# A change to a kernel

A Trainium2 kernel in raw Bass. Each change is traced through the code before it is run; then its result is given, and at the end why.

## The inputs

From the reference program:

~~~python
D_MODEL = 1024
BATCH = 1
SEQ = 256
DEPTH = 2
DEC_BATCH = 1
DEC_SEQ = 256
PAST_LEN = 128
SSD_EXPAND = 2
D_INNER = SSD_EXPAND * D_MODEL
SSD_HEAD_DIM = 64
SSD_HEADS = D_INNER // SSD_HEAD_DIM
SSD_GROUPS = 8
SSD_STATE = 128
SSD_CHUNK = 128
D_CONV = 5
GN = SSD_GROUPS * SSD_STATE
CONV_DIM = D_INNER + 2 * GN
ATTN_HEAD_DIM = 64
HEADS_PER_GROUP = 8
DILATION_GROUPS = ((128, 1), (512, 4), (2048, 16))
ATTN_HEADS = HEADS_PER_GROUP * len(DILATION_GROUPS)
ATTN_WIDTH = ATTN_HEADS * ATTN_HEAD_DIM
ATTN_OUT_WIDTH = HEADS_PER_GROUP * ATTN_HEAD_DIM
REL_BUCKETS = 32
REL_MAX_DISTANCE = 1024
PEER_HEADS = 8
PEER_N_KEYS = 128
PEER_EXPERTS = PEER_N_KEYS * PEER_N_KEYS
PEER_KEY_DIM = 256
PEER_HALF = PEER_KEY_DIM // 2
PEER_TOPK = 16
PEER_TOKEN_BLOCK = 128
RMS_EPS = 1e-6
OFF_XBC = D_INNER
OFF_DT = OFF_XBC + CONV_DIM
OFF_Q = OFF_DT + 2 * SSD_HEADS
OFF_K = OFF_Q + ATTN_WIDTH
OFF_V = OFF_K + ATTN_WIDTH
OFF_GATE = OFF_V + ATTN_WIDTH
_drawn_inputs = setup_inputs
def setup_inputs(seed: int = 0) -> dict:
    key = jax.random.key(seed)
    ks = jax.random.split(key, 24)
    f32 = jnp.float32
    nrm = lambda k, shape, scale: jax.random.normal(k, shape, f32) * scale
    dt0 = jnp.exp(jax.random.uniform(ks[7], (DEPTH, 2, SSD_HEADS), f32, np.log(1e-3), np.log(1e-1)))
    return {
        'x_prompt': nrm(ks[0], (BATCH, SEQ, D_MODEL), 1.0),
        'x_sample': nrm(ks[1], (DEC_BATCH, DEC_SEQ, D_MODEL), 1.0),
        'rel_bias': nrm(ks[2], (REL_BUCKETS, ATTN_HEADS), 0.5),
        'norm1_w': 1.0 + nrm(ks[3], (DEPTH, D_MODEL), 0.05),
        'w_in': nrm(ks[4], (DEPTH, D_MODEL, IN_COLS), D_MODEL ** -0.5),
        'conv_w': nrm(ks[5], (DEPTH, D_CONV, CONV_DIM), D_CONV ** -0.5),
        'conv_b': nrm(ks[6], (DEPTH, CONV_DIM), 0.01),
        'A_log': jnp.log(jax.random.uniform(ks[8], (DEPTH, 2, SSD_HEADS), f32, 1.0, 16.0)),
        'dt_bias': dt0 + jnp.log(-jnp.expm1(-dt0)),
        'D_skip': 1.0 + nrm(ks[9], (DEPTH, SSD_HEADS), 0.1),
        'ssd_norm_w': 1.0 + nrm(ks[10], (DEPTH, D_INNER), 0.05),
        'w_ssd_out': nrm(ks[11], (DEPTH, D_INNER, D_MODEL), D_INNER ** -0.5),
        'w_attn_out': nrm(ks[12], (DEPTH, ATTN_OUT_WIDTH, D_MODEL), ATTN_OUT_WIDTH ** -0.5),
        'w_out': nrm(ks[13], (DEPTH, D_MODEL, D_MODEL), D_MODEL ** -0.5),
        'norm2_w': 1.0 + nrm(ks[14], (DEPTH, D_MODEL), 0.05),
        'w_query': nrm(ks[15], (DEPTH, D_MODEL, PEER_HEADS * PEER_KEY_DIM), D_MODEL ** -0.5),
        'sub_keys': nrm(ks[16], (DEPTH, 2, PEER_N_KEYS, PEER_HALF), PEER_HALF ** -0.5),
        'expert_u': nrm(ks[17], (DEPTH, PEER_EXPERTS, D_MODEL), D_MODEL ** -0.5),
        'expert_v': nrm(ks[18], (DEPTH, PEER_EXPERTS, D_MODEL), PEER_HEADS ** -0.5),
        'final_norm_w': 1.0 + nrm(ks[19], (D_MODEL,), 0.05),
    }
def setup_inputs(seed=0):
    import zlib
    import numpy as np
    out = dict(_drawn_inputs(seed))
    spreads = {}
    factors = {}
    for name, (base, spread) in spreads.items():
        noise = np.random.default_rng([zlib.crc32(name.encode()), seed]).standard_normal(out[name].shape)
        drawn = base * np.exp(spread * noise) if base else spread * noise
        out[name] = __import__('jax').numpy.asarray(drawn.astype(out[name].dtype))
    for name, factor in factors.items():
        out[name] = (out[name] * factor).astype(out[name].dtype)
    return out
~~~

## The kernel

This version passes the check below. Parts that the changes do not touch are left out, as marked.

~~~python
from contextlib import ExitStack
import numpy as np
import concourse.bass as bass
from concourse import mybir
F32 = mybir.dt.float32
BF16 = mybir.dt.bfloat16
U32 = mybir.dt.uint32
U16 = mybir.dt.uint16
ALU = mybir.AluOpType
ACT = mybir.ActivationFunctionType
AX = mybir.AxisListType.X
P = 128
D = 1024
KD = D // P
SEQ = 256
# ... lines 16 to 20 left out
GROUPS = 8
RH = 4
HD = 64
SSD_HEADS = 32
# ... lines 25 to 27 left out
NG = 3
# ... lines 29 to 47 left out
NEG = -1e30
# ... lines 49 to 62 left out
DIAGS = 5
# ... lines 64 to 97 left out
def place(name, i=0, f=0.0):
    return AT[name] + EACH[name] * (i + f)
# ... lines 100 to 111 left out
PW_DTB = PW_CONV + GROUPS * 32
# ... lines 113 to 116 left out
C_ID, C_LE, C_GE, C_ONE, C_MF, C_MB, C_I16 = 0, 128, 256, 384, 512, 640, 768
CW = C_I16 + 16
RW = 2 * SEQ
BW = SEQ + P
# ... lines 121 to 127 left out
def constants():
# ... lines 129 to 134 left out
    c[:, C_MF:C_MF + P] = np.where(i[None, :] >= i[:, None], 0.0, NEG)
    c[:, C_MB:C_MB + P] = np.where(i[None, :] <= i[:, None], 0.0, NEG)
    c[:, C_I16:C_I16 + 16] = np.arange(16)
    return c
def bias_constants():
    d = np.arange(RW) - (SEQ - 1)
    hot = (t5_bucket(d)[None, :] == np.arange(REL_BUCKETS)[:, None]).astype(np.float32)
    mask = np.full((NG * 8, RW), NEG, np.float32)
    for g, (win, dil) in enumerate(WINDOWS):
        ok = (d % dil == 0) & (np.abs(d // dil) <= (win // 2) // dil)
        mask[g * 8:(g + 1) * 8, ok] = 0.0
    out = np.zeros((56, RW), np.float32)
    out[0:32] = hot
    out[32:56] = mask
# ... lines 149 to 151 left out
        self.sem, self.per_pass = sem, per_pass
    def at(self, m, n):
        return m * self.per_pass + n
def spread(ap, axis, n):
    s = ap.unsqueeze(axis)
    shape = list(s.shape)
    shape[axis] = n
    return s.broadcast_to(shape)
# ... lines 160 to 167 left out
def build(nc, x_prompt, x_sample, consts, biases, rel, par, w_ssd, w_att, w_mrg, w_out, w_qry, w_uv,
          w_n2, w_final, y_prompt, y_sample):
    with ExitStack() as ctx:
        def sb(name, shape, dt=F32):
            return ctx.enter_context(nc.sbuf_tensor(name, shape, dt))
        def sem(name):
# ... lines 174 to 180 stand in the diff
        sums = ctx.enter_context(nc.psum_tensor("sums", [P, 2, 512], F32))
        def pb(i, n=512):
            return banks[:, i, 0:n]
        def pb2(i):
# ... lines 185 to 191 left out
        cst = sb("cst", [P, CW])
# ... lines 193 to 206 left out
        ident = cst[:, C_ID:C_ID + P]
        le = cst[:, C_LE:C_LE + P]
        ge = cst[:, C_GE:C_GE + P]
        ones = cst[:, C_ONE:C_ONE + P]
        WORDS = 10768
        arena = sb("arena", [P, WORDS])
        used = [0]
        def cut(*shape, dt=F32):
            n = 1
            for s in shape:
                n *= s
            words = n if dt in (F32, U32) else (n + 1) // 2
            o = used[0]
            used[0] += words
            assert used[0] <= WORDS, used[0]
            v = arena[:, o:o + words]
            if dt is not F32:
                v = v.bitcast(dt)
            if len(shape) > 1:
                names = " ".join(f"d{i}" for i in range(len(shape)))
                v = v.rearrange(f"p ({names}) -> p {names}", **{f"d{i}": s for i, s in enumerate(shape)})
            return v
        xn = [cut(D) for _ in range(2)]
        used[0] = 0
        sc = cut(2, 2 * PH * P)
        junk = cut(D)
        n2b = cut(D)
        after_n = used[0]
# ... lines 235 to 241 stand in the diff
        E = cut(RH, 6 * P)
        Eb = E.rearrange("p r (k c) -> p r k c", c=P)
        cxb1 = [cut(SEQ) for _ in range(2)]
        late_room = used[0]
        zs1 = cut(2, SEQ)
        y3 = cut(2, SEQ)
        sq = cut(2, SEQ)
        sqsum = cut(2, SEQ)
        while_heads = used[0]
        CBs = cut(2 * SEQ)
        cxa = [cut(SEQ) for _ in range(2)]
        cxb = [[cut(SEQ) for _ in range(2)], cxb1]
        zs = [cut(2, SEQ), zs1]
        spare = used[0]
# ... lines 256 to 262 stand in the diff
        qk = [cut(SEQ) for _ in range(6)]
        vtok = cut(2, 3 * P)
        Pm = cut(4, 3 * SEQ)
        PTt = [cut(6 * SEQ) for _ in range(2)]
        mx, nm, den, rden = (cut(4) for _ in range(4))
        assert used[0] >= while_heads
        BM = cut(6, BW)
        used[0] = 0
        mT = cut(8, SEQ)
        sg = [[cut(SEQ) for _ in range(2)] for _ in range(2)]
        t1, t2 = cut(SEQ), cut(SEQ)
        def routing_room(whole):
            at = [0]
            def part(*shape, dt=F32):
# ... lines 277 to 282 left out
                v = v if dt is F32 else v.bitcast(dt)
# ... lines 284 to 286 left out
                return v.rearrange(f"p ({names}) -> p {names}", **{f"d{i}": s for i, s in enumerate(shape)})
# ... lines 288 to 294 left out
        used[0] = while_heads
        v16x16 = [cut(4 * SLOTS_T), late_keys[:, :]]
        work = [cut(4 * SLOTS_T), late_keys[:, :]]
# ... lines 298 to 303 left out
        used[0] = spare
        ij = cut(2, SLOTS_T, dt=BF16)
        Ge = cut(PH, TOPK)
        gsum = cut(PH)
        grec = cut(PH)
        qT = [yT[:, n, :] for n in range(2 * PH)]
        used[0] = 0
        fin = [cut(D) for _ in range(2)]
        used[0] = 4 * D
        fjunk = cut(D)
        wfin = cut(D)
        w_in = [sem(f"w_in{j}") for j in range(RING)]
        unit = count("unit", NU)
# ... lines 317 to 319 left out
        n_ss, n_ms, n_sqrt, n_rs, n_xn, n_xn1, n_tr, hT_ok = (count(n, k) for n, k in (
            ("n_ss", 4), ("n_ms", 2), ("n_sqrt", 2), ("n_rs", 2), ("n_xn", 2), ("n_xn1", 2), ("n_tr", 8), ("hT_ok", 8)))
        dt_mm, dt_ax, dt_u, dt_w, dt_ln, dt_a, dt_c, dt_l, dt_cs, dt_T = (count(n, k) for n, k in (
# ... lines 323 to 330 stand in the diff
            ("sq_ok", 1), ("y_ok", 2), ("sq_sum", 1)))
        r_mm, r_ms, r_sq, r_ok = (count(n, 1) for n in ("r_mm", "r_ms", "r_sq", "r_ok"))
        bm_in = count("bm_in", 16 * 4)
        p_ev, vt_mm, vt_ok, s_mm, s_v, s_nm, p_x, p_r, p_f, t_mm, t_ev, o_mm, o_ok = (count(n, 4 * k) for n, k in (
            ("p_ev", 6), ("vt_mm", 1), ("vt_ok", 2), ("s_mm", 4), ("s_v", 4), ("s_nm", 4), ("p_x", 4), ("p_r", 1),
            ("p_f", 4), ("t_mm", 6), ("t_ev", 6), ("o_mm", 1), ("o_ok", 1)))
        sg_ok, m_v, mT_ok = count("sg_ok", 16), count("m_v", 24), count("mT_ok", 8)
        out_mm, x_mid, n2_in = count("out_mm", 1), count("x_mid", 2), count("n2_in", 16)
        q_ev, q_s, q_sv = count("q_ev", 16), count("q_s", PH), count("q_sv", PH)
        k_v, i_ok, s_d, s_e, s_v2 = (sem(n) for n in ("k_v", "i_ok", "s_d", "s_e", "s_v2"))
        xn_ok = count("xn_ok", 2)
        g_in = [sem(f"g_in{n}") for n in range(NB)]
        u_done, g_ge, g_w, d_ok, v_pe, v_dve = (sem(n) for n in ("u_done", "g_ge", "g_w", "d_ok", "v_pe", "v_dve"))
        x_add = count("x_add", 2)
# ... lines 345 to 361 left out
        def _(sp):
            sp.dma_start(cst[:, :], consts).then_inc(cst_in, 16)
# ... lines 364 to 366 left out
            def load(m, u):
# ... lines 368 to 374 left out
                src = {"ssd": lambda: w_ssd[l, i, j], "att": lambda: w_att[l, i, j], "mrg": lambda: w_mrg[l, i, j],
                       "out": lambda: w_out[l, j], "qry": lambda: w_qry[l, j]}[name]()
                cols = 512 if name == "mrg" and j == 4 else UNIT
                sp.dma_start(ring_of(u)[:, 0:cols], src[:, 0:cols]).then_inc(w_in[s], 16)
            for m in range(PASSES):
                for n, u in enumerate(UNITS):
# ... lines 381 to 384 left out
            for s, dst in enumerate((y_prompt, y_sample)):
# ... lines 386 to 392 left out
        def _(pool):
# ... lines 394 to 396 left out
            for hp in range(4):
                for j in range(2):
                    src = bass.AP(tensor=r_dram.tensor, offset=(2 * hp + j) * RW + P - 1, ap=[[8 * RW, NG], [-1, P], [1, BW]])
# ... lines 400 to 420 stand in the diff
                pool.wait_ge(m_ok.sem, m_ok.at(m, 2 * GROUPS))
                pool.wait_ge(bias_out, 16 * 8)
                bias_tiles(0)
# ... lines 424 to 441 left out
            def tick(p, k):
                n = p * SLOTS_P + k
                if n == 0:
                    for first in range(AHEAD):
                        gather(first)
# ... lines 447 to 455 left out
        def _(pe):
# ... lines 457 to 459 left out
            def project(m, name, i, j, out, rhs, start=True, stop=True, k0=0, n=KD):
                w = ring_of((name, i, j))
                loaded(pe, m, (name, i, j))
                for k in range(n):
                    mm = pe.matmul(out, w[:, k * P:(k + 1) * P], rhs[:, k0 + k, :], start=start and k == 0,
                                   stop=stop and k == n - 1)
                mm.then_inc(unit.sem, 1)
            def mixer(m):
                def norm(w):
                    for t in range(2):
# ... lines 470 to 473 left out
                        for half in range(2):
                            for k in range(4):
                                kk = 4 * half + k
                                mm = pe.transpose(pb(2 * t + half)[:, k * P:(k + 1) * P], xn[t][:, kk * P:(kk + 1) * P], ident)
                            mm.then_inc(n_tr.sem, 1)
# ... lines 479 to 486 left out
                for t in range(2):
                    for k in range(KD):
                        mm = pe.matmul(pb(4)[:, t * 64:(t + 1) * 64], hT[:, k, t * P:(t + 1) * P],
                                       pr[:, PW_WDT + 64 * k:PW_WDT + 64 * (k + 1)], start=(k == 0), stop=(k == KD - 1))
                mm.then_inc(dt_mm.sem, 1)
                def decay_sums():
                    pe.wait_ge(dt_a.sem, dt_a.at(m, 1))
                    for d, tri in ((0, le), (1, ge)):
                        first, second = (0, 1) if d == 0 else (1, 0)
                        cols = slice(32 * d, 32 * d + 32)
                        for t, parts in ((first, [(tri, first)]), (second, [(ones, first), (tri, second)])):
                            for n, (tile, src) in enumerate(parts):
                                pe.matmul(pb(4)[:, t * 64 + 32 * d:t * 64 + 32 * d + 32], tile, da[:, src, cols],
                                          start=(n == 0), stop=(n == len(parts) - 1))
                    for d, tri in ((0, le), (1, ge)):
                        first, second = (0, 1) if d == 0 else (1, 0)
                        cols = slice(32 * d, 32 * d + 32)
                        for t, parts in ((first, [(tri, first)]), (second, [(ones, first), (tri, second)])):
                            for n, (tile, src) in enumerate(parts):
# ... lines 506 to 511 stand in the diff
                        pe.wait_ge(y_v.sem, y_v.at(m, 2 * g))
                    else:
                        pe.wait_ge(dt_T.sem, dt_T.at(m, 2))
                    for q in range(2):
                        for si in range(2):
                            for r in (2 * q, 2 * q + 1):
                                mm = pe.matmul(pb(4)[64 * (r % 2):64 * (r % 2) + 64, q * SEQ:(q + 1) * SEQ],
                                               xtok[:, si, r * HD:(r + 1) * HD],
                                               E[:, r, P + si * SEQ:P + (si + 1) * SEQ], start=(si == 0), stop=(si == 1))
                    mm.then_inc(y_mm.sem, 1)
                for g in range(GROUPS):
                    for j in range(6):
                        if g:
                            if j == 0:
                                pe.wait_ge(cb_ev.sem, cb_ev.at(m, g))
                            elif j == 1:
                                pe.wait_ge(xt_ok.sem, xt_ok.at(m, g))
                            elif j < 4:
                                pe.wait_ge(c_ok.sem, c_ok.at(m, 4 * g - 4 + j + 1))
                            elif j == 4:
                                pe.wait_ge(z_s.sem, z_s.at(m, g))
# ... lines 533 to 538 stand in the diff
                    yield place("ssd", g, 0.93)
                    pe.wait_ge(c_s.sem, c_s.at(m, 4 * g + 2))
                    for si in range(2):
                        mm = pe.matmul(pb(0)[:, si * SEQ:(si + 1) * SEQ], cxa[0][:, si * P:(si + 1) * P], cxa[1],
                                       start=True, stop=True)
                    mm.then_inc(cb_mm.sem, 1)
                    pe.wait_ge(c_s.sem, c_s.at(m, 4 * g + 4))
                    for t in range(2):
                        for i in range(2):
                            mm = pe.transpose(pb(1)[:, t * SEQ + i * P:t * SEQ + (i + 1) * P],
                                              cxb[g % 2][i][:, t * P:(t + 1) * P], ident)
                    mm.then_inc(xt_mm.sem, 1)
                    yield place("ssd", g, 1.0)
                for hp in range(4):
                    for u in range(6):
                        if hp == 0:
                            if u == 0:
                                pe.wait_ge(cb_ev.sem, cb_ev.at(m, GROUPS))
                            elif u == 1:
                                pe.wait_ge(xt_ok.sem, xt_ok.at(m, GROUPS))
                            elif u == 4:
                                pe.wait_ge(y_v.sem, y_v.at(m, 2 * GROUPS))
                            elif u == 5:
                                pe.wait_ge(z_s.sem, z_s.at(m, GROUPS))
                        elif u < 4:
                            pe.wait_ge(t_ev.sem, t_ev.at(m, 6 * hp - 6 + (5, 6, 3, 4)[u]))
                        elif u == 4:
                            pe.wait_ge(o_ok.sem, o_ok.at(m, hp))
# ... lines 567 to 573 stand in the diff
                    def scores(qt):
                        if qt == 0:
                            pe.wait_ge(p_ev.sem, p_ev.at(m, 6 * hp + 6))
                        else:
                            pe.wait_ge(s_v.sem, s_v.at(m, 4 * hp + 2))
                        for g in range(NG):
                            for j in range(2):
                                hd = slice(64 * j, 64 * j + 64)
                                mm = pe.matmul(pb2(2 + 2 * j)[:, g * SEQ:(g + 1) * SEQ], qk[2 * g][hd, qt * P:(qt + 1) * P],
                                               qk[2 * g + 1][hd, :], start=True, stop=True)
                                if g == NG - 1:
                                    mm.then_inc(s_mm.sem, 1)
                    def values_of(t):
                        first = ("att", hp, 6)
# ... lines 588 to 590 left out
                        w = ring_all[:, SLOT[first] * UNIT:(SLOT[first] + 3) * UNIT]
                        for k in range(KD):
                            mm = pe.matmul(pb(t, 3 * P), hT[:, k, t * P:(t + 1) * P], w[:, k * 3 * P:(k + 1) * 3 * P],
                                           start=(k == 0), stop=(k == KD - 1))
                        if t == 0:
                            mm.then_inc(vt_mm.sem, 1)
                        else:
                            mm.then_inc(unit.sem, 3)
# ... lines 599 to 606 left out
                    if hp == 0:
                        pe.wait_ge(s_v.sem, s_v.at(m, 4))
                        pe.wait_ge(sq_sum.sem, sq_sum.at(m, GROUPS))
                        for i in range(2):
                            mm = pe.matmul(pb(5, SEQ), ones, sqsum[:, i, :], start=(i == 0), stop=(i == 1))
                        mm.then_inc(r_mm.sem, 1)
                    for n in range(6):
# ... lines 614 to 617 left out
                        elif n >= 4:
                            pe.wait_ge(t_ev.sem, t_ev.at(m, 6 * hp + n - 3))
                        for q in range(4):
                            gk, qt = 2 * mm3 + q // 2, q % 2
                            mm = pe.transpose(pb((0, 1, 2, 3, 0, 1)[n])[:, q * P:(q + 1) * P],
                                              Pm[:, 2 * qt + j, gk * P:(gk + 1) * P], ident)
                        mm.then_inc(t_mm.sem, 1)
                    yield place("att", hp, 0.88)
                    pe.wait_ge(t_ev.sem, t_ev.at(m, 6 * hp + 6))
                    for gk in range(6):
                        g, kt = gk // 2, gk % 2
                        for j in range(2):
                            mm = pe.matmul(pb(4)[64 * j:64 * j + 64, 0:SEQ], vtok[:, kt, g * P + 64 * j:g * P + 64 * j + 64],
                                           PTt[j][:, gk * SEQ:(gk + 1) * SEQ], start=(gk == 0), stop=(gk == 5))
                    mm.then_inc(o_mm.sem, 1)
# ... lines 633 to 635 left out
                pe.wait_ge(y_ok.sem, y_ok.at(m, 2 * GROUPS))
                for c in range(8):
                    def free(o):
# ... lines 639 to 644 left out
                        elif o % 6 == 4:
# ... lines 646 to 660 left out
                for k in range(KD):
# ... lines 662 to 664 left out
                    for t in range(2):
                        for nh in range(2):
                            mm = pe.matmul(pb(2 + 2 * t + nh), mT[:, k, t * P:(t + 1) * P], ring_of(u)[:, nh * 512:(nh + 1) * 512],
                                           start=k == 0, stop=k == KD - 1)
                            if k == KD - 1 and t == 0 and nh:
                                mm.then_inc(out_mm.sem, 1)
                    mm.then_inc(unit.sem, 1)
# ... lines 672 to 675 left out
                def key_scores(h):
# ... lines 677 to 679 left out
                    for t in range(2):
                        for s in range(2):
                            mm = pe.matmul(pb(4 + h % 2)[:, t * 2 * P + s * P:t * 2 * P + (s + 1) * P],
                                           qT[2 * h + s][:, t * P:(t + 1) * P], pr[:, PW_KEYS + s * P:PW_KEYS + (s + 1) * P],
                                           start=True, stop=True)
                    mm.then_inc(q_s.sem, 1)
# ... lines 686 to 693 left out
            def tick(p, k):
                for q in sums_after(k):
# ... lines 696 to 704 left out
                    for h in range(2):
                        mm = pe.matmul(sum_banks(p, t)[:, h, :], diag[e % DIAGS][:, :],
                                       rows[n % NB][:, D + 512 * h:D + 512 * h + 512], start=q == mine[0], stop=q == mine[-1])
                    mm.then_inc(v_pe, 1)
# ... lines 709 to 713 left out
        def _(act):
# ... lines 715 to 720 left out
            def softmax(n):
                m, t, lo, hi = PARTS[n]
                act.wait_ge(s_d, n + 1)
                act.activation(Ge[:, lo:hi], Ge[:, lo:hi], ACT.Exp).then_inc(s_e, 1)
            def mixer(m):
# ... lines 726 to 746 left out
                act.activation(aexp, pr[:, PW_ALOG:PW_ALOG + 64], ACT.Exp).then_inc(dt_u.sem, 1)
                yield place("norm", 0, 0.92)
                act.wait_ge(dt_ax.sem, dt_ax.at(m, 1))
                act.activation(du, dax, ACT.Exp, scale=-1.0).then_inc(dt_u.sem, 1)
                act.wait_ge(dt_w.sem, dt_w.at(m, 1))
# ... lines 752 to 766 stand in the diff
                        act.wait_ge(sq_sum.sem, sq_sum.at(m, g))
                    act.activation(sq, y3, ACT.Square).then_inc(sq_ok.sem, 1)
                    if m and g == 4:
                        act.wait_ge(s_v2, 3 * part_of(m - 1, SLOTS_T) + 3)
                    for i in range(2):
# ... lines 772 to 790 stand in the diff
                    yield place("ssd", g, 0.81)
                    for j in range(4):
                        act.wait_ge(c_ok.sem, c_ok.at(m, 4 * g + j + 1))
                        act.activation(conv_out(g, j), conv_out(g, j), ACT.Silu).then_inc(c_s.sem, 1)
                    if g >= 2:
                        act.wait_ge(y3_ok.sem, y3_ok.at(m, g - 1))
                    act.wait_ge(unit.sem, used_up(m, "ssd", g, 5))
                    act.activation(zs[g % 2], pb(5).rearrange("p (i t) -> p i t", i=2), ACT.Silu).then_inc(z_s.sem, 1)
                    yield place("ssd", g, 0.97)
                    act.wait_ge(cb_mm.sem, cb_mm.at(m, g + 1))
                    if g:
                        act.wait_ge(m_ok.sem, m_ok.at(m, 2 * g))
                    act.activation(CBs, pb(0), ACT.Copy).then_inc(cb_ev.sem, 1)
                    act.wait_ge(xt_mm.sem, xt_mm.at(m, g + 1))
                    act.activation(xtok, pb(1).rearrange("p (t c) -> p t c", t=2), ACT.Copy).then_inc(xt_ok.sem, 1)
# ... lines 806 to 819 stand in the diff
                            after_heads(GROUPS - 1)
                    if hp == 1:
                        act.wait_ge(r_ms.sem, r_ms.at(m, 1))
# ... lines 823 to 827 left out
                    for c in range(4):
                        act.wait_ge(s_nm.sem, s_nm.at(m, 4 * hp + c + 1))
                        act.activation(Pm[:, c, :], Pm[:, c, :], ACT.Exp, bias=nm[:, c:c + 1],
                                       accum_out=den[:, c:c + 1]).then_inc(p_x.sem, 1)
                    yield place("att", hp, 0.8)
                    act.wait_ge(unit.sem, used_up(m, "att", hp, 8))
# ... lines 834 to 870 left out
            def tick(p, k):
# ... lines 872 to 883 left out
                for q in (k - 1, k):
                    if sum_on_pe(p, q):
# ... lines 886 to 889 left out
                        act.activation(diag[e % DIAGS][:, :], ident, ACT.Copy, scale=wgt[:, q:q + 1]).then_inc(d_ok, 1)
# ... lines 891 to 907 left out
        def _(v):
            v.wait_ge(cst_in, 16)
            v.tensor_copy(iota16[:, :], cst[:, C_I16:C_I16 + 16]).then_inc(iota_ok, 1)
            v.wait_ge(rel_in, 48)
            v.wait_ge(rel_mm, 1)
            v.tensor_tensor(row_rel[0:NG * 8], pb(0)[0:NG * 8, :], mask_rel[0:NG * 8], ALU.add).then_inc(row_ok, 1)
            v.wait_ge(iota_ok, 1)
            v.wait_ge(x_in, 16)
            def best16(at, src, val, pos):
                def step(n, ins):
                    ins.then_inc(k_v, 1)
# ... lines 919 to 940 left out
            def route(n, piece):
# ... lines 942 to 946 left out
                def link(ins):
                    steps[0] += 1
                    ins.then_inc(k_v, 1)
# ... lines 950 to 980 left out
                elif piece == 1:
                    link(v.tensor_copy(iint[:, :, ks], ij[:, :, ks]))
                    for n in range(4):
                        ins = v.tensor_scalar(bits[:, n, :, ks], iint[:, :, ks], 1 << n, None, ALU.bitwise_and)
# ... lines 985 to 995 left out
                else:
                    link(v.tensor_scalar(row[t][:, ks], idh[t][:, 0, ks], float(P), float(l * EXPERTS), ALU.mult, ALU.add))
                    v.tensor_tensor(idx[:, 2 * b + t, ks], row[t][:, ks], idh[t][:, 1, ks], ALU.add).then_inc(i_ok, 1)
                    if n:
                        v.wait_ge(s_v2, 3 * n)
                    v.tensor_tensor(Ge[:, hs], cvh[:, hs], spread(cvh[:, hs, 0], 2, TOPK), ALU.subtract).then_inc(s_d, 1)
            def gates(n):
# ... lines 1003 to 1005 left out
                v.tensor_reduce(gsum[:, hs], Ge[:, hs], AX, ALU.add).then_inc(s_v2, 1)
# ... lines 1007 to 1009 left out
                v.tensor_tensor(gate[:, 2 * (m % 2) + t, ks].rearrange("p (h k) -> p h k", h=hi - lo), Ge[:, hs],
                                spread(grec[:, hs], 2, TOPK), ALU.mult).then_inc(s_v2, 1)
            def mixer(m):
                l, b = m // 2, m % 2
                def norm(w, name):
                    yield place(name, 0, 0.2)
                    v.wait_ge(n_ss.sem, n_ss.at(m, 2 * w + 2))
                    v.tensor_scalar(stat[:, 4:6], stat[:, 0:2], 1.0 / D, EPS, ALU.mult, ALU.add).then_inc(n_ms.sem, 1)
# ... lines 1018 to 1023 left out
                    for n in range(4):
# ... lines 1025 to 1027 left out
                        v.tensor_tensor(hT[:, 4 * half:4 * half + 4, t * P:(t + 1) * P],
                                        pb(n).rearrange("p (k t) -> p k t", k=4),
                                        spread(pr[:, o:o + 4], 2, P), ALU.mult).then_inc(hT_ok.sem, 1)
# ... lines 1031 to 1036 left out
                def link(ins):
                    step[0] += 1
                    ins.then_inc(dt_v.sem, 1)
                    v.wait_ge(dt_v.sem, dt_v.at(m, step[0]))
                link(v.tensor_tensor(dr0, pb(4, P).rearrange("p (t h) -> p t h", t=2),
                                     spread(pr[:, PW_DTB:PW_DTB + 64], 1, 2), ALU.add))
                v.scalar_tensor_tensor(out=dax, in0=dr0, scalar=-1.0, in1=dr0, op0=ALU.mult, op1=ALU.max).then_inc(dt_ax.sem, 1)
                v.wait_ge(dt_u.sem, dt_u.at(m, 2))
                v.tensor_scalar(dw, du, 1.0, None, ALU.add).then_inc(dt_w.sem, 1)
                v.wait_ge(dt_w.sem, dt_w.at(m, 1))
                link(v.tensor_scalar(dd, dw, -1.0, None, ALU.add))
                link(v.tensor_scalar(dz, dd, 0.0, None, ALU.is_equal))
                link(v.tensor_tensor(dd, dd, dz, ALU.add))
# ... lines 1050 to 1052 left out
                link(v.tensor_tensor(dd, dd, dz, ALU.add))
                link(v.tensor_tensor(dd, dd, du, ALU.mult))
                v.scalar_tensor_tensor(out=dtv, in0=dr0, scalar=0.0, in1=dd, op0=ALU.max, op1=ALU.add).then_inc(dt_v.sem, 1)
                v.wait_ge(dt_v.sem, dt_v.at(m, 9))
                v.scalar_tensor_tensor(out=da, in0=dtv, scalar=-1.0, in1=spread(aexp, 1, 2),
                                       op0=ALU.mult, op1=ALU.mult).then_inc(dt_a.sem, 1)
                v.tensor_scalar(dtc, dtv, 1e-37, None, ALU.max).then_inc(dt_c.sem, 1)
                def conv(g, j):
                    v.wait_ge(c_acc.sem, c_acc.at(m, 4 * g + j + 1))
                    for q, k in enumerate((0, 1, 3, 4)):
# ... lines 1063 to 1065 left out
                        col = PW_CONV + g * 32 + 8 * j + k
                        ins = v.scalar_tensor_tensor(out=acc, in0=pb(j)[:, lo + o:lo + o + w], scalar=pr[:, col:col + 1], in1=acc,
                                                     op0=ALU.mult, op1=ALU.add)
                        if q < 3:
                            ins.then_inc(c_tap.sem, 1)
# ... lines 1071 to 1083 stand in the diff
                    v.tensor_tensor(own, own, Eb[:, :, 0:6:5, :], ALU.add).then_inc(added.sem, 1)
                    v.wait_ge(added.sem, added.at(m, g + 1))
                    v.wait_ge(cb_ev.sem, cb_ev.at(m, g + 1))
                    for q in range(2):
                        both = E[:, 2 * q:2 * q + 2, P:5 * P]
                        v.tensor_tensor(both, both, spread(CBs, 1, 2), ALU.mult).then_inc(m_ok.sem, 1)
                def after_heads(g):
                    v.wait_ge(y_mm.sem, y_mm.at(m, g + 1))
                    if g:
                        v.wait_ge(y_ok.sem, y_ok.at(m, 2 * g))
                    for i in range(2):
                        q = PW_CONV + g * 32 + 8 * (2 + i) + 6
                        v.scalar_tensor_tensor(out=y3[:, i, :], in0=cxb[g % 2][i], scalar=pr[:, q:q + 1],
                                               in1=pb(4)[:, i * SEQ:(i + 1) * SEQ], op0=ALU.mult, op1=ALU.add).then_inc(y_v.sem, 1)
                    v.wait_ge(y_v.sem, y_v.at(m, 2 * g + 2))
                    v.wait_ge(z_s.sem, z_s.at(m, g + 1))
                    v.tensor_tensor(y3, y3, zs[g % 2], ALU.mult).then_inc(y3_ok.sem, 1)
                def squares(g):
                    v.wait_ge(sq_ok.sem, sq_ok.at(m, g + 1))
                    if g:
                        v.wait_ge(sq_sum.sem, sq_sum.at(m, g))
                        v.tensor_tensor(sqsum, sqsum, sq, ALU.add).then_inc(sq_sum.sem, 1)
                    else:
                        v.tensor_copy(sqsum, sq).then_inc(sq_sum.sem, 1)
                for g in range(GROUPS):
                    if g:
                        yield place("ssd", g, 0.07)
# ... lines 1111 to 1120 stand in the diff
                        if g == 0 and j == 2:
                            yield place("ssd", g, 0.47)
                            v.wait_ge(dt_cs.sem, dt_cs.at(m, 1))
                            v.wait_ge(dt_l.sem, dt_l.at(m, 1))
                            v.scalar_tensor_tensor(out=bneg, in0=pb(4, P).rearrange("p (t h) -> p t h", t=2), scalar=-1.0,
                                                   in1=lndt, op0=ALU.mult, op1=ALU.add).then_inc(dt_T.sem, 1)
                            v.tensor_copy(aT[0:64], pb(4)[0:64, 256:512]).then_inc(dt_T.sem, 1)
# ... lines 1128 to 1140 stand in the diff
                yield place("att", 0, 0.43)
                squares(GROUPS - 1)
                for hp in range(4):
                    yield place("att", hp, 0.53)
# ... lines 1145 to 1147 left out
                    else:
                        v.wait_ge(sq_sum.sem, sq_sum.at(m, GROUPS))
                    for c in range(4):
# ... lines 1151 to 1153 left out
                        v.tensor_tensor_reduce(Pm[:, c, :].rearrange("p (g k) -> p g k", g=NG),
                                               pb2(2 + 2 * j)[:, 0:3 * SEQ].rearrange("p (g k) -> p g k", g=NG), near,
                                               1.0, -3e38, ALU.add, ALU.max, mx[:, c:c + 1]).then_inc(s_v.sem, 1)
# ... lines 1157 to 1166 left out
                    if hp == 0:
                        yield place("att", hp, 0.95)
                        v.wait_ge(r_mm.sem, r_mm.at(m, 1))
                        v.tensor_scalar(rstdB[:, :], pb(5, SEQ), 1.0 / D_INNER, EPS, ALU.mult, ALU.add).then_inc(r_ms.sem, 1)
                    if hp == 1:
                        v.wait_ge(r_sq.sem, r_sq.at(m, 1))
                        v.reciprocal(rstdB[:, :], rstdB[:, :]).then_inc(r_ok.sem, 1)
                        v.wait_ge(y_ok.sem, y_ok.at(m, 2 * GROUPS))
                for c in range(8):
# ... lines 1176 to 1191 left out
                    v.tensor_tensor(mT[:, c, :], t1, t2, ALU.add).then_inc(mT_ok.sem, 1)
                yield place("out", 0, 0.98)
                for t in range(2):
# ... lines 1195 to 1199 left out
                    v.tensor_tensor(xo, xo, pb2(2 + 2 * t), ALU.add).then_inc(x_mid.sem, 1)
# ... lines 1201 to 1225 left out
            def add_sums(p, t):
# ... lines 1227 to 1231 left out
                v.tensor_tensor(xo, xo, sum_banks(p, t).rearrange("p b d -> p (b d)"), ALU.add).then_inc(x_add.sem, 1)
            def tick(p, k):
# ... lines 1234 to 1239 left out
                v.tensor_tensor_reduce(u, u, xn2[:, (n // SLOTS_T) % 3, :], 1.0, 0.0, ALU.mult, ALU.add, hid[:, k:k + 1]).then_inc(u_done, 1)
                for q in sums_after(k):
# ... lines 1242 to 1248 left out
                    v.scalar_tensor_tensor(out=xo, in0=rows[before % NB][:, D:], scalar=wgt[:, q:q + 1], in1=xo,
                                           op0=ALU.mult, op1=ALU.add).then_inc(v_dve, 1)
# ... lines 1251 to 1254 left out
            def final(s, t):
                n = 2 * s + t
                v.wait_ge(f_ss, n + 1)
                v.tensor_scalar(stat[:, 20 + n:21 + n], stat[:, 16 + n:17 + n], 1.0 / D, EPS, ALU.mult, ALU.add).then_inc(f_v, 1)
# ... lines 1259 to 1289 left out
        att = np.zeros((4, 9, P, UNIT), np.float32)
        for hp in range(4):
# ... lines 1292 to 1343 left out
~~~

## The check

Each version is built for the chip and then run in the instruction-level simulator with its race detector on. The run must end, and the outputs must be finite and agree with the reference within bounds. A version can fail by a data race, a semaphore race, a deadlock, NaN or inf, wrong values, a read of memory that it has not written, or a refusal by the build. The simulator fills memory that was never written with NaN and refuses most reads of bytes that still belong to an earlier tile.

## Change 1, to the kernel above

~~~diff
--- before.py
+++ after.py
@@ -174,7 +174,6 @@
             return ctx.enter_context(nc.semaphore(name))
         def count(name, per_pass):
             return Count(sem(name), per_pass)
-        a_dram = nc.dram_tensor("a_rows", [2, SSD_HEADS, SEQ], F32).ap()
         r_dram = nc.dram_tensor("bias_rows", [NG * 8, RW], F32).ap()
         bias_dram = nc.dram_tensor("bias_tiles", [4, P, 6, BW], F32).ap()
         banks = ctx.enter_context(nc.psum_tensor("banks", [P, 6, 512], F32))
@@ -235,7 +234,9 @@
         first = rows[NB - 1]
         rel_w, hot_rel, mask_rel, row_rel = first[:, 3 * RW:3 * RW + NG * 8], first[:, 0:RW], first[:, RW:2 * RW], first[:, 2 * RW:3 * RW]
         used[0] = 0
-        aBC = cut(2, RH, SEQ)
+        used[0] = 6 * SEQ
+        aT = cut(SEQ)
+        used[0] = 2 * RH * SEQ
         bneg = cut(2, 64)
         xtok = cut(2, 2 * P)
         decays = used[0]
@@ -256,7 +257,6 @@
         used[0] = decays
         dr0, dax, du, dw, dln, dd, dz, da, dtv, dtc, lndt = (cut(2, 64) for _ in range(11))
         aexp = cut(64)
-        aT = cut(SEQ)
         def conv_out(g, j):
             return cxa[j] if j < 2 else cxb[g % 2][j - 2]
         used[0] = 0
@@ -323,8 +323,8 @@
             ("dt_mm", 1), ("dt_ax", 1), ("dt_u", 2), ("dt_w", 1), ("dt_ln", 1), ("dt_a", 1), ("dt_c", 1), ("dt_l", 1),
             ("dt_cs", 1), ("dt_T", 2)))
         dt_v = count("dt_v", 9)
-        aT_out, bc_in = count("aT_out", 16), count("bc_in", 16 * GROUPS)
-        masked, ex, added, m_ok = (count(n, k * GROUPS) for n, k in (("masked", 2), ("ex", 4), ("added", 1), ("m_ok", 2)))
+        bc_mm, bc_far = count("bc_mm", 4 * GROUPS), count("bc_far", 4 * GROUPS)
+        masked, ex, added, m_ok = (count(n, k * GROUPS) for n, k in (("masked", 4), ("ex", 4), ("added", 1), ("m_ok", 2)))
         c_acc, c_tap, c_ok, c_s = (count(n, k * GROUPS) for n, k in (("c_acc", 4), ("c_tap", 12), ("c_ok", 4), ("c_s", 4)))
         z_s, cb_mm, cb_ev, xt_mm, xt_ok, y_mm, y_v, y3_ok, sq_ok, y_ok, sq_sum = (count(n, k * GROUPS) for n, k in (
             ("z_s", 1), ("cb_mm", 1), ("cb_ev", 1), ("xt_mm", 1), ("xt_ok", 1), ("y_mm", 1), ("y_v", 2), ("y3_ok", 1),
@@ -400,21 +400,6 @@
                     dst = bias_dram[hp, :, 3 * j:3 * j + 3, :].rearrange("q g k -> g q k")
                     pool.dma_start(dst, src).then_inc(bias_out, 16)
             def mixer(m):
-                def decay_rows(g):
-                    src = spread(a_dram[:, g * RH:(g + 1) * RH, :].rearrange("d h t -> d (h t)"), 0, P)
-                    pool.dma_start(aBC.rearrange("p d h t -> p d (h t)"), src).then_inc(bc_in.sem, 16)
-                yield place("ssd", 0, 0.5)
-                pool.wait_ge(dt_T.sem, dt_T.at(m, 2))
-                if m:
-                    pool.wait_ge(bc_in.sem, bc_in.at(m, 0))
-                pool.dma_start(a_dram.rearrange("d h t -> (d h) t"), aT[0:64]).then_inc(aT_out.sem, 16)
-                yield place("ssd", 0, 0.65)
-                pool.wait_ge(aT_out.sem, aT_out.at(m, 16))
-                decay_rows(0)
-                for g in range(1, GROUPS):
-                    yield place("ssd", g, 0.4)
-                    pool.wait_ge(ex.sem, ex.at(m, 4 * g))
-                    decay_rows(g)
                 def bias_tiles(hp):
                     pool.dma_start(BM, bias_dram[hp]).then_inc(bm_in.sem, 16)
                 yield place("att", 0, 0.22)
@@ -506,6 +491,18 @@
                                 mm = pe.matmul(pb(4)[32 * d:32 * d + 32, 256 + t * P:256 + (t + 1) * P], da[:, src, cols], tile,
                                                start=(n == 0), stop=(n == len(parts) - 1))
                     mm.then_inc(dt_cs.sem, 1)
+                def decay_rows(g, c):
+                    if c:
+                        pe.wait_ge(bc_far.sem, bc_far.at(m, 4 * g + c))
+                    elif g:
+                        pe.wait_ge(y_v.sem, y_v.at(m, 2 * g))
+                    else:
+                        pe.wait_ge(dt_T.sem, dt_T.at(m, 2))
+                    for i in range(2):
+                        at = 32 * (c // 2) + RH * g + 2 * (c % 2) + i
+                        mm = pe.matmul(pb(4)[:, i * SEQ:(i + 1) * SEQ], ident[0:64, at:at + 1].broadcast_to([64, P]), aT[0:64],
+                                       start=True, stop=True)
+                    mm.then_inc(bc_mm.sem, 1)
                 def heads(g):
                     pe.wait_ge(m_ok.sem, m_ok.at(m, 2 * g + 2))
                     if g:
@@ -533,6 +530,8 @@
                         project(m, "ssd", g, j, pb(j, SEQ) if j < 4 else pb(5)[:, (j - 4) * SEQ:(j - 3) * SEQ], hT)
                         if g == 0 and j == 2:
                             decay_sums()
+                        if g and j < 4:
+                            decay_rows(g - 1, j)
                         yield place("ssd", g, 0.133 * (j + 1))
                     if g:
                         heads(g - 1)
@@ -567,7 +566,11 @@
                         else:
                             pe.wait_ge(s_v.sem, s_v.at(m, 4 * hp))
                             pe.wait_ge(r_ms.sem, r_ms.at(m, 1))
+                        if hp == 0 and u == 0:
+                            decay_rows(GROUPS - 1, 0)
                         project(m, "att", hp, u, pb(u, SEQ), hT)
+                        if hp == 0 and u < 3:
+                            decay_rows(GROUPS - 1, u + 1)
                         yield place("att", hp, 0.077 * (u + 1))
                         if hp == 0 and u == 3:
                             heads(GROUPS - 1)
@@ -752,15 +755,20 @@
                 act.activation(dln, dw, ACT.Ln).then_inc(dt_ln.sem, 1)
                 act.wait_ge(dt_c.sem, dt_c.at(m, 1))
                 act.activation(lndt, dtc, ACT.Ln).then_inc(dt_l.sem, 1)
-                def exps(g, rs):
-                    act.wait_ge(masked.sem, masked.at(m, 2 * g + 2))
+                def exps(g, c):
+                    d, rs = c // 2, (2 * (c % 2), 2 * (c % 2) + 1)
+                    rows_of = pb(4).rearrange("p (r t) -> p r t", r=2)
+                    act.wait_ge(masked.sem, masked.at(m, 4 * g + c + 1))
+                    for i, r in enumerate(rs):
+                        col = 32 * d + RH * g + r
+                        k, si, src = ((2, 0, rows_of[:, i, P:]), (3, 1, rows_of[:, i, 0:P]))[d]
+                        ins = act.activation(Eb[:, r, k, :], src, ACT.Exp, bias=bneg[:, si, col:col + 1])
+                    ins.then_inc(bc_far.sem, 1)
                     for r in rs:
-                        for k, d, si, src in ((1, 0, 0, None), (2, 0, 0, aBC[:, 0, r, P:2 * P]), (5, 0, 1, None),
-                                              (3, 1, 1, aBC[:, 1, r, 0:P]), (4, 1, 1, None), (0, 1, 0, None)):
-                            col = 32 * d + RH * g + r
-                            ins = act.activation(Eb[:, r, k, :], Eb[:, r, k, :] if src is None else src, ACT.Exp,
-                                                 bias=bneg[:, si, col:col + 1])
-                        ins.then_inc(ex.sem, 1)
+                        col = 32 * d + RH * g + r
+                        for k, si in (((1, 0), (5, 1)), ((4, 1), (0, 0)))[d]:
+                            ins = act.activation(Eb[:, r, k, :], Eb[:, r, k, :], ACT.Exp, bias=bneg[:, si, col:col + 1])
+                    ins.then_inc(ex.sem, 1)
                 def after_heads(g):
                     act.wait_ge(y3_ok.sem, y3_ok.at(m, g + 1))
                     if g:
@@ -772,19 +780,17 @@
                         o = PW_CONV + g * 32 + 8 * (2 + i) + 7
                         act.activation(yT[:, 2 * g + i, :], y3[:, i, :], ACT.Copy, scale=pr[:, o:o + 1]).then_inc(y_ok.sem, 1)
                 for g in range(GROUPS):
-                    if g:
-                        yield place("ssd", g, 0.05)
-                        exps(g - 1, (0, 1))
                     for j in range(4):
                         o = PW_CONV + g * 32 + 8 * j
                         yield place("ssd", g, 0.133 * (j + 1) + 0.01)
-                        if g and j == 1:
-                            exps(g - 1, (2, 3))
                         act.wait_ge(unit.sem, used_up(m, "ssd", g, j))
                         if j >= 2 and g >= 2:
                             act.wait_ge(y_v.sem, y_v.at(m, 2 * g - 2))
                         act.activation(conv_out(g, j), pb(j, SEQ), ACT.Identity, bias=pr[:, o + 5:o + 6],
                                        scale=pr[:, o + 2:o + 3]).then_inc(c_acc.sem, 1)
+                        if g:
+                            yield place("ssd", g, 0.133 * (j + 1) + 0.05)
+                            exps(g - 1, j)
                     if m and g == LATE_STEPS - 1:
                         yield place("ssd", g, 0.64)
                         softmax(part_of(m - 1, SLOTS_T))
@@ -806,14 +812,15 @@
                     yield place("ssd", g, 1.02)
                     if g:
                         after_heads(g - 1)
-                yield place("att", 0, 0.05)
-                exps(GROUPS - 1, range(4))
                 for hp in range(4):
                     for u in range(6):
+                        if hp == 0 and u < 4:
+                            yield place("att", 0, 0.077 * u + 0.04)
+                            exps(GROUPS - 1, u)
                         yield place("att", hp, 0.077 * (u + 1) + 0.01)
                         act.wait_ge(unit.sem, used_up(m, "att", hp, u))
                         if hp == 0 and u == 0:
-                            act.wait_ge(ex.sem, ex.at(m, 4 * GROUPS))
+                            act.wait_ge(y_mm.sem, y_mm.at(m, GROUPS - 1))
                         act.activation(qk[u], pb(u, SEQ), ACT.Copy, scale=HD ** -0.5 if u % 2 == 0 else 1.0).then_inc(p_ev.sem, 1)
                         if hp == 0 and u == 3:
                             yield place("att", 0, 0.37)
@@ -1071,13 +1078,12 @@
                             v.wait_ge(c_tap.sem, c_tap.at(m, 12 * g + 3 * j + q + 1))
                         else:
                             ins.then_inc(c_ok.sem, 1)
-                def mask(g):
-                    v.wait_ge(bc_in.sem, bc_in.at(m, 16 * (g + 1)))
-                    if g:
-                        v.wait_ge(y_mm.sem, y_mm.at(m, g))
-                    for d, first, c in ((0, 1, C_MF), (1, 0, C_MB)):
-                        v.tensor_tensor(Eb[:, :, first:first + 5:4, :], aBC[:, d].rearrange("p r (k c) -> p r k c", c=P),
-                                        spread(spread(cst[:, c:c + P], 1, 2), 1, RH), ALU.add).then_inc(masked.sem, 1)
+                def mask(g, c):
+                    first, tri = ((1, C_MF), (0, C_MB))[c // 2]
+                    r = 2 * (c % 2)
+                    v.wait_ge(bc_mm.sem, bc_mm.at(m, 4 * g + c + 1))
+                    v.tensor_tensor(Eb[:, r:r + 2, first:first + 5:4, :], pb(4).rearrange("p (r k c) -> p r k c", r=2, c=P),
+                                    spread(spread(cst[:, tri:tri + P], 1, 2), 1, 2), ALU.add).then_inc(masked.sem, 1)
                 def weigh(g):
                     v.wait_ge(ex.sem, ex.at(m, 4 * g + 4))
                     own = Eb[:, :, 1:5:3, :]
@@ -1111,10 +1117,11 @@
                         if g >= 2:
                             squares(g - 2)
                     for j in range(4):
+                        yield place("ssd", g, 0.133 * (j + 1) + 0.03)
+                        if g:
+                            mask(g - 1, j)
                         yield place("ssd", g, 0.133 * (j + 1) + 0.08)
                         conv(g, j)
-                        if g and j == 2:
-                            weigh(g - 1)
                         if m and g < LATE_STEPS:
                             for n in LATE_PIECES[4 * g + j]:
                                 route(part_of(m - 1, SLOTS_T), n)
@@ -1128,13 +1135,18 @@
                     if m and g == LATE_STEPS - 1:
                         yield place("ssd", g, 0.66)
                         gates(part_of(m - 1, SLOTS_T))
+                    if g:
+                        yield place("ssd", g, 0.67)
+                        weigh(g - 1)
                     yield place("ssd", g, 0.95)
                     if g:
                         after_heads(g - 1)
-                    mask(g)
-                yield place("att", 0, 0.05)
+                yield place("att", 0, 0.02)
                 squares(GROUPS - 2)
-                yield place("att", 0, 0.22)
+                for c in range(4):
+                    yield place("att", 0, 0.077 * c + 0.03)
+                    mask(GROUPS - 1, c)
+                yield place("att", 0, 0.3)
                 weigh(GROUPS - 1)
                 yield place("att", 0, 0.33)
                 after_heads(GROUPS - 1)
~~~

### Trace

**Step 1. The diff by hunk.**
- `a_dram` goes; `aBC` goes; `aT` moves to word `6 * SEQ` of the arena, and `bneg` still starts at `2 * RH * SEQ`.
- The old `aT` in the `decays` list goes.
- `aT_out` and `bc_in` go; `bc_mm`, `bc_far` (4 per group) appear; `masked` rises from 2 to 4 per group.
- Pool loses its DRAM write and broadcast loads.
- PE gains `decay_rows(g, c)`, writing all of `pb(4)`, called in ssd groups 1..7 and in att hp 0.
- ACT `exps(g, c)` works on two heads of one direction, reading `pb(4)`.
- The ACT wait before `qk` changes from `ex` to `y_mm`.
- DVE `mask(g, c)` reads `pb(4)`; `weigh` moves later; att places change.

**Step 2. Arena addresses.** `aT` takes words 1536..1791. `bneg` is at 2048..2175, `xtok` at 2176..2687, so `decays` = 2688 as before, and `E` is 2688..5759. The old `aT` lay inside `E`; now it must live through all groups. Does anything overwrite 1536..1791 meanwhile? `qk` is six times 256, 0..1535, and stops one word short. `vtok` is 1536..2303 and does overlap. It is filled from matmuls of `values_of`, which PE issues after `decay_rows(7, 3)`. The Trainium skill's TensorE page says matmuls start and complete in program order, so `vt_mm` implies the last read of `aT` is over. `xn[1]` (1024..2047) overlaps too, but DVE consumed its transposes into `hT` before it writes `aT`.

**Step 3. Matmul operands.** The stationary operand is `ident[0:64, at:at + 1].broadcast_to([64, P])`, 64 partitions by 128 with step 0; the moving one is `aT[0:64]`, 64 by 256; the output is 128 by 256. Every output row is row `at` of `aT`. For g=0, c=0: `at` = 0, 1. For g=3, c=2: 32+12+0 = 44, 45. For g=7, c=3: 32+28+2+1 = 63, the last row. `decay_sums` puts direction d in rows `32 * d`, so the row is direction and head. Both operands start at partition 0. The two halves fill 512 fp32, one bank, and each is a single start-and-stop matmul, so the second clearing bits cannot hurt the first. A zero step along the free dimension is not forbidden by the operand rule, where only dim 0 must step one row; the build's acceptance is a small open point.

**Step 4. Mask and exponent indices.** For c=0 and 1, d=0: `first` = 1, the slice `1:6:4` gives blocks 1 and 5. For c=2 and 3, `0:5:4` gives blocks 0 and 4. Shapes are [P, 2, 2, 128] on both inputs. Old `exps`, d=0: blocks 1 (si 0), 2 (si 0, columns P onward), 5 (si 1); new: 2 far, then (1,0), (5,1). Old d=1: 3 (si 1, columns 0..P), 4 (si 1), 0 (si 0); new is the same. `col` is unchanged. All 24 blocks of E are written before `weigh`. Values agree.

**Step 5. Counts.** `bc_mm`, `masked`, `bc_far`, `ex` each rise once per c, four per group, 32 per pass, equal to their `per_pass`. `weigh(g)` waits `ex` at 4g+4, reached after c=3.

**Step 6. Bank 4 ordering.** Could PE overwrite `pb(4)` while DVE still reads it, since c>0 waits only for ACT's `bc_far`? ACT starts with `masked.at(m, 4 * g + c + 1)`, so `bc_far` 4g+c follows both `mask(g, c-1)` and the far reads. The same wait keeps ACT and DVE from reading the bank together, which the PSUM page counts as a collision. For c=0 the wait is `y_v` at 2g, after DVE read `heads(g-1)`; for g=0 it is `dt_T` 2, after both DVE reads of the sums and the write of `aT`. `heads(g)` waits `m_ok`, behind `ex` of c=3. In att, `project` of u=4 uses bank 4 only after `y_v` 16.

**Step 7. Writes to E.** `mask` lost its wait on `y_mm` g. DVE already waited it in `after_heads(g-1)`, earlier in its queue, and `bc_mm` of c=0 stands behind `y_v` 2g. ACT's far blocks come after `masked`. WAR holds for E. `lndt`, `da` and others under E die before `dt_T` 2, while the first mask comes in group 1.

**Step 8. Other removed waits.** Does `qk` need the old wait on `ex`? It protected `aBC`, now gone; 0..1535 has no ssd-phase occupant shown. Pool's remaining wait for `BM` is `m_ok` at 16, and DVE has passed `after_heads(6)` by then, so `cxb[0]` and `zs[0]` are free; CBs is read by `weigh(7)` itself.

**Step 9. Deadlock within the mixer.** Group 1: PE does project 0, `decay_rows(0,0)`. ACT does Identity of unit 0, then `exps(0,0)`, waiting on DVE's `mask(0,0)`, which waits `bc_mm` 1. DVE then runs `conv(1,0)` on `c_acc`, already issued. PE's project 1 waits `xt_ok` 1 from group 0, then `decay_rows(0,1)` waits `bc_far` 1. Trips j=2 and 3 wait `c_ok` of the previous group. `weigh(0)` follows `conv(1,3)`, and ACT has issued `exps(0,3)` without needing it. `heads(0)` comes after project 5. In att, `decay_rows(7,0)` precedes project 0, and each exps precedes the matching `qk` copy; `weigh(7)` precedes PE's heads at 0.308. No cycle.

**Step 10. Interleaving with ticks.** PE issues `decay_rows(g-1, j)` at about 0.133j, while its producer `exps(g-1, j-1)` stands at 0.133j+0.05 and the mask at +0.03. A tick merged into that gap can run on DVE before the producer but on PE after the waiter. If such a tick waited for PE's same tick, a cycle would arise. The passing code already has such inversions, for example PE's u=4 at 0.308, which waits `y_v` from DVE's 0.33. That does not settle all the new ones. ACT's diagonals rotate over 5, which suggests slack; the waits in `tick` and the call of `add_sums` are left out, so no cycle is shown.

**Step 11. Forecast.** Values, counts, addresses and bank order all close. The riskiest new access is PE's rewrite of `pb(4)` for c>0, closed by `act.wait_ge(masked.sem, masked.at(m, 4 * g + c + 1))` ahead of `bc_far`. The leftover risk is a deadlock through unseen ticks, then a refusal of the step-0 weights. The forecast is a pass.

Verdict before the run: it passes the check (chance of passing: 77 in 100).

### Result

The version passed the check. It also gave the right result on a Trainium2 chip.

## Why change 1 passed

A near version failed with a data race:

~~~text
RaceCondition: Single-core race (core 0)
WRITE(arena) without proper synchronization with prior op READ(arena) which is PE instruction #601, but this WRITE is only synchronized with PE instructions through #599.
Prior Instruction I-6157 :  PE Matmult out=[dt.float32@banks_set+2304:[[3072, 128], [1, 256]]] in=[dt.float32@arena_set:[[10768, 64], [1, 256]], dt.float32@cst_set+31:[[784, 64], [0, 128]]] start_tensor_calc=True stop_tensor_calc=True tile_size=(64, 128) tile_position=(0, 0)  update:S[bc_mm]++1
[cut]
~~~

From that version to this one:

~~~diff
--- before.py
+++ after.py
@@ -235,4 +235,5 @@
         rel_w, hot_rel, mask_rel, row_rel = first[:, 3 * RW:3 * RW + NG * 8], first[:, 0:RW], first[:, RW:2 * RW], first[:, 2 * RW:3 * RW]
         used[0] = 0
+        used[0] = 6 * SEQ
         aT = cut(SEQ)
         used[0] = 2 * RH * SEQ
~~~

The weak point is the new lifetime of `aT`. It used to be read once by Pool's store to DRAM; now the PE streams `aT[0:64]` in every `decay_rows` call. In att hp 0, `decay_rows(GROUPS - 1, u + 1)` runs after `project` of u = 0, 1 and 2. The ACT copy into `qk[0]` waits only for unit 0 and `y_mm` at 7, so it may run while three of those reads are still due.

`used[0] = 6 * SEQ` keeps them apart: `qk` fills words 0 to 1535 and `aT` starts at 1536.

The near version lacks that line, so `aT` sits at words 0 to 255, exactly `qk[0]`. Its message fits. The read has arena offset 0 on 64 partitions, and the stationary operand is column 31 = 28 + 2 + 1, which is `decay_rows(7, 1)` with i = 1. Output offset 2304 = 4 * 512 + 256 is the second half of bank 4. The write is ordered only through PE #599, likely the last matmul of unit 0, with #601 two later. The write is not named; it is likely the ACT copy into `qk[0]`.

The deciding rule, that a write must be ordered after earlier reads of its bytes, comes from the message; the addresses come from the code.

The trace in hindsight. Step 2 decided it: it placed `aT` at 1536..1791 against `qk` at 0..1535, the one separation that the near version lacks.

Step 2's `vtok` overlap (1536..2303) closes on PE program order, stated by a skill page, but the call of `values_of` and the `vtok` copy are left out. Step 10 rested on unseen `tick` waits.

The result settles two doubts: the build accepted the step-0 stationary operand of step 3, and this build ran to the end without the deadlock feared in step 10. The right result on the chip is reported separately from the simulator's pass.

To carry over. When a change turns a one-time read of a buffer in a shared arena into repeated reads, list every later tenant of its words and check that each one's first write waits for the last read, or that the words are disjoint.
